# A change to a kernel

A Trainium2 kernel in Tile for eight cores. Each change is traced through the code before it is run; then its result is given, and at the end why.

## The inputs

From the reference program:

~~~python
D_MODEL = 1024
BATCH = 1
SEQ = 512
DEPTH = 2
CTX_LEN = 256
GRID_W = 64
POOL_WIDTH = D_MODEL // 4
POOL_WINDOWS = (2, 4, 8, 16)
POOL_GROUP = POOL_WIDTH // len(POOL_WINDOWS)
SGU_WIDTH = D_MODEL // 4
SGU_HEADS = 4
SGU_HEAD_DIM = SGU_WIDTH // SGU_HEADS
SGU_CHUNK = 128
ATTN_WIDTH = D_MODEL - POOL_WIDTH - SGU_WIDTH
HEAD_DIM = 64
N_HEADS = ATTN_WIDTH // HEAD_DIM
N_KV_HEADS = 2
KV_GROUP = N_HEADS // N_KV_HEADS
KV_WIDTH = N_KV_HEADS * HEAD_DIM
Q_BLOCK = 128
ROPE_THETA = 10000.0
ROPE_AXIS_FREQS = HEAD_DIM // 4
MIX_WIDTH = POOL_WIDTH + SGU_WIDTH + ATTN_WIDTH
OFF_POOL = 0
OFF_U = OFF_POOL + POOL_WIDTH
OFF_V = OFF_U + SGU_WIDTH
OFF_Q = OFF_V + SGU_WIDTH
OFF_K = OFF_Q + ATTN_WIDTH
OFF_VAL = OFF_K + KV_WIDTH
IN_WIDTH = OFF_VAL + KV_WIDTH
N_EXPERTS = 16
EXPERT_FF = D_MODEL
EC_CAPACITY_FACTOR = 2
DN_ALPHA = (2 * DEPTH) ** 0.25
DN_BETA = (8 * DEPTH) ** -0.25
LN_EPS = 1e-6
kernel_name = "hybrid_pool_sgu_gqa_ec_moe_deepnorm"
~~~

The reference program's inputs, by name, type and shape, before any split over the cores:

~~~text
x: bfloat16 [1, 512, 1024]
c: bfloat16 [1, 1024]
ctx: bfloat16 [1, 256, 1024]
c_ctx: bfloat16 [1024]
w_mod: bfloat16 [2, 1024, 6144]
b_mod: bfloat16 [2, 6144]
w_in: bfloat16 [2, 1024, 1536]
pool_w: bfloat16 [2, 4, 64, 64]
pool_scale: bfloat16 [2, 256]
sgu_g: bfloat16 [2, 4, 64]
sgu_w: bfloat16 [2, 4, 128, 128]
sgu_b: bfloat16 [2, 4, 128]
q_g: bfloat16 [2, 64]
k_g: bfloat16 [2, 64]
w_out: bfloat16 [2, 1024, 1024]
ln1_g: bfloat16 [2, 1024]
ln1_b: bfloat16 [2, 1024]
w_router: bfloat16 [2, 1024, 16]
w1: bfloat16 [2, 16, 1024, 1024]
w3: bfloat16 [2, 16, 1024, 1024]
w2: bfloat16 [2, 16, 1024, 1024]
ln2_g: bfloat16 [2, 1024]
ln2_b: bfloat16 [2, 1024]
~~~

## The kernel

This version passes the check below. Parts that the changes do not touch are left out, as marked.

~~~python
import numpy as np
import ml_dtypes
import concourse.bass as bass
import concourse.tile as tile
from concourse import mybir
F32, BF, I32 = mybir.dt.float32, mybir.dt.bfloat16, mybir.dt.int32
ACTF, ALU = mybir.ActivationFunctionType, mybir.AluOpType
AX = mybir.AxisListType
G8 = [list(range(8))]
ALPHA = 4.0 ** 0.25
EPS = 1e-6
ALL = ("core_a", "core_b", "hbm")
def input_shard_spec():
    return {
        "x": (None, ALL, None),
        "ctx": (None, ALL, None),
        "w1": (None, ALL, None, None),
        "w3": (None, ALL, None, None),
        "w2": (None, ALL, None, None),
    }
NB = 1024 + 256 + 96 + 768
def _per_core_consts():
# ... lines 23 to 26 left out
    for c in range(8):
        for nm, L, n, off, ni in (("x", 512, 64, 0, 4), ("c", 256, 32, 1024, 2)):
            b = np.zeros((128, ni, 4, n), np.float32)
            for i in range(ni):
# ... lines 31 to 37 left out
            out[c, :, off:off + ni * 4 * n] = b.reshape(128, -1)
# ... lines 39 to 42 left out
        for i in range(6):
            for j in range(128):
                R, p = j // 16, j % 16
                if i < 4 and R // 2 == c // 2:
                    out[c, (R % 2) * 64 + i * 16 + p, 1376 + i * 128 + j] = 1
                if i >= 4 and R // 4 == c // 4:
                    out[c, (R % 4) * 32 + (i - 4) * 16 + p, 1376 + i * 128 + j] = 1
# ... lines 50 to 68 left out
def kernel(tc, ins, outs):
    nc = tc.nc
    V, S, P, T = nc.vector, nc.scalar, nc.gpsimd, nc.tensor
    pc_np, rope_np = _per_core_consts()
    cb_np, cf_np = _shared_consts()
    pc_d = nc.inline_tensor(pc_np, name="pc_consts")
# ... lines 75 to 82 left out
    pid = nc.partition_id()
    from contextlib import ExitStack
    es = ExitStack()
    with es:
        cp = es.enter_context(tc.sbuf_pool(name="cp", bufs=1))
        ew = es.enter_context(tc.sbuf_pool(name="ew", bufs=6))
        wk = es.enter_context(tc.sbuf_pool(name="wk", bufs=1))
        w2p = es.enter_context(tc.sbuf_pool(name="w2p", bufs=2))
        pb = es.enter_context(tc.psum_pool(name="pb", bufs=2))
        psm = es.enter_context(tc.psum_pool(name="psm", bufs=2))
        ptp = es.enter_context(tc.psum_pool(name="ptp", bufs=2))
        def big():
            return pb.tile([128, 1024], F32, name="big")
        def sm():
            return psm.tile([128, 512], F32, name="sm")
        def tpt():
            return ptp.tile([128, 1024], BF, name="tpt")
        def gather(dst, src, pat, kind="repeat"):
            with tc.collective(replica_groups=G8, shared_outs=[dst], sems=1) as cc:
                (recv,) = cc.sems
                inc = cc.remote_dma_broadcast_einops(dst, src, remote_sem=recv, sizes=({"p": 16} if "(i p)" in pat or "(S p)" in pat or "(R p)" in pat else None), **{kind: pat})
                return cc.wait_inc(recv, inc, acquire=[dst])
        es.enter_context(tc.manual_schedule())
        DEP = mybir.DependencyInfo(mybir.DependencyClass.Sync, mybir.DependencyReason.DATA)
        def ld(out, in_, after=None, **kw):
            d = nc.sync.dma_start(out=out, in_=in_, **kw)
            if after is not None:
                tc.add_manual_dep(d.ins, after.ins.name, DEP, reason="keeps the exchange window free of weight loads")
            return d
# ... lines 112 to 114 left out
        def load_wma(l, after=None):
            src = ins["w_mod"][l, :, bass.ds(pid * 256, 256)].rearrange("(p k) n -> p k n", p=128)
            for h in range(2):
                ld(wm[l][:, 4 * h:4 * h + 4, 0:256], src[:, 4 * h:4 * h + 4, :], after)
        def load_wmb(l, after=None):
            src = ins["w_mod"][l, :, bass.ds(pid * 512 + 2048, 512)].rearrange("(p k) n -> p k n", p=128)
            for h in range(2):
                ld(wm[l][:, 4 * h:4 * h + 4, 256:768], src[:, 4 * h:4 * h + 4, :], after)
        def load_win(l, hb, after=None, hs=range(4)):
            src = ins["w_in"][l].rearrange("(k p) n -> p k n", p=128)
# ... lines 125 to 127 left out
            for h in hs:
                ld(t[:, 2 * h:2 * h + 2, :], src[:, 2 * h:2 * h + 2, hb * 768:(hb + 1) * 768], after)
        def load_wout(l, after=None, parts=(0, 1)):
            if l not in wout:
                wout[l] = ew.tile([128, 8, 1024], BF, name="wout", tag="ew")
            t = wout[l]
            w = ins["w_out"][l]
            for h in range(2):
                if 0 in parts:
                    ld(t[:, 2 * h:2 * h + 2, :], w[h * 256:h * 256 + 256, :].rearrange("(k p) n -> p k n", p=128), after)
            for h in range(2):
                if 1 in parts:
                    ld(t[h * 64:h * 64 + 64, 4:8, :], w[512 + h * 256:768 + h * 256, :].rearrange("(k p) n -> p k n", p=64), after)
        def load_e(l, e, nm, after=None, hs=range(4)):
            if (l, e, nm) not in EW:
                EW[l, e, nm] = ew.tile([128, 8, 1024], BF, name=f"{nm}_{l}_{e}", tag="ew")
            t = EW[l, e, nm]
            src = ins[nm][l, e].rearrange("(k p) n -> p k n", p=128)
            for h in hs:
                ld(t[:, 2 * h:2 * h + 2, :], src[:, 2 * h:2 * h + 2, :], after)
# ... lines 148 to 153 left out
        xin = wk.tile([96, 1024], BF, name="xin", tag="t2k", bufs=2)
        condr = cp.tile([128, 2, 8], BF, name="condr")
        nc.scalar.dma_start(out=condr[:, 0, :], in_=ins["c"][0, :].rearrange("(p k) -> p k", p=128))
        nc.scalar.dma_start(out=condr[:, 1, :], in_=ins["c_ctx"][:].rearrange("(p k) -> p k", p=128))
        ld(xin[0:64, :], ins["x"][0])
        ld(xin[64:96, :], ins["ctx"][0])
# ... lines 160 to 162 left out
        def load_brow(l):
            browt[l] = cp.tile([1, 768], BF, name="brow")
            ld(browt[l][:, 0:256], ins["b_mod"][l:l + 1, bass.ds(pid * 256, 256)])
            ld(browt[l][:, 256:768], ins["b_mod"][l:l + 1, bass.ds(pid * 512 + 2048, 512)])
# ... lines 167 to 171 left out
        nc.gpsimd.dma_start(out=gqk[:, :, 0, :], in_=ins["q_g"][:, :].unsqueeze(0).to_broadcast([96, 2, 64]))
        nc.gpsimd.dma_start(out=gqk[:, :, 1, :], in_=ins["k_g"][:, :].unsqueeze(0).to_broadcast([96, 2, 64]))
        rope = cp.tile([96, 128], F32, name="rope")
        nc.gpsimd.dma_start(out=rope[:], in_=rope_d[bass.ds(pid, 1), :, :].rearrange("o p n -> (o p) n"))
        ownb = cp.tile([96, 1], I32, name="ownb")
        nc.gpsimd.dma_start(out=ownb[:], in_=own_d[bass.ds(pid, 1), :, :].rearrange("o p n -> (o p) n"))
        cf = cp.tile([128, 193], F32, name="cf")
        ident, sel = cb[:, 0:128], cb[:, 128:704].rearrange("p (i m) -> p i m", i=6)
        identf, iota, slot = cf[:, 0:128], cf[:, 128:192], cf[:, 192:193]
        pc = cp.tile([128, NB], BF, name="pc")
        bandx = pc[:, 0:1024].rearrange("p (i g m) -> p i g m", i=4, g=4)
        bandc = pc[:, 1024:1280].rearrange("p (i g m) -> p i g m", i=2, g=4)
        Esel = pc[:, 1280:1376]
        perm = pc[:, 1376:2144].rearrange("p (i j) -> p i j", i=6)
        sgt = cp.tile([96, 2, 256], BF, name="sgt")
        swt = cp.tile([128, 2, 4, 128], BF, name="swt")
        sbt = cp.tile([128, 2, 4], BF, name="sbt")
# ... lines 189 to 203 stand in the diff
            ld(cf[:], cf_d[:, :], a)
        lnp = {}
        def load_ln(l, nms, after=None):
            for nm in nms:
                lnp[l, nm] = wk.tile([96, 1024], BF, name="t" + nm, tag="ln" + nm[-1])
                ld(lnp[l, nm][:], ins[nm][l:l + 1, :].to_broadcast([96, 1024]), after)
        S.preload_act_table_set("natural_log_exp_and_others")
        def warm(n):
            ps = ptp.tile([128, 512], F32, name="warm", tag="tpt")
            for _ in range(n):
                T.matmul(ps[:], onesb[:, 0:128], onesb[:, 0:512], start=True, stop=True)
        warm(10)
        sc1_ = cp.tile([128, 2, 8], F32, name="scond_e")
        V.tensor_scalar(sc1_[:], condr[:], -80.0, None, ALU.max)
        S.activation(sc1_[:], sc1_[:], ACTF.Exp, scale=-1.0)
# ... lines 219 to 223 left out
        V.tensor_copy(scr[:, :, 0:64], scond[:, :, 0:1].to_broadcast([128, 8, 64]))
        V.tensor_copy(scr[:, :, 64:96], scond[:, :, 1:2].to_broadcast([128, 8, 32]))
        mall, mrow, half = {}, {}, {}
        def mod_cols(l):
            ps = big()
            for k in range(8):
                for j in range(2):
                    T.matmul(ps[:, 2 * j:2 * j + 2], wm[l][:, k, j * 128:(j + 1) * 128], scond[:, k, :], start=(k == 0 and j == 0), stop=False)
            for j in range(2):
                T.matmul(ps[:, 2 * j:2 * j + 2], browt[l][0:1, j * 128:(j + 1) * 128], onesb[0:1, 0:2], start=False, stop=(j == 1))
            mine = cp.tile([128, 4], F32, name=f"mmine{l}")
            half["mm", l] = V.tensor_copy(mine[:], ps[:, 0:4])
            ev = cp.tile([128, 8, 4], F32, name=f"mall{l}")
            mall[l] = ev
# ... lines 238 to 248 stand in the diff
        def mod_gather(l):
            t = wk.tile([96, 8, 512], BF, name="modt")
            half["modt", l] = gather(t[:], mrow[l][:], "R p f -> S p R f")
            f = t[:].rearrange("p r n -> p (r n)")
            modt[l] = {nm: f[:, j * 1024:(j + 1) * 1024] for nm, j in (("g1", 0), ("sh2", 1), ("sc2", 2), ("g2", 3))}
        def mod_prep1(l):
            m = mall[l][:].rearrange("p r (j c) -> p (r j) c", c=2)
            SC = wk.tile([128, 8, 96], BF, name="SC")
            SH = wk.tile([128, 8, 96], BF, name="SH")
            for c, lo, n in ((0, 0, 64), (1, 64, 32)):
                V.tensor_scalar(SC[:, :, lo:lo + n], m[:, 8:16, c:c + 1].to_broadcast([128, 8, n]), 1.0, None, ALU.add)
                V.tensor_copy(SH[:, :, lo:lo + n], m[:, 0:8, c:c + 1].to_broadcast([128, 8, n]))
            return SC, SH
        sp = {}
        def prep_rope(l):
            d = sp.setdefault(l, {})
            for nm, g, sc in (("k", 1, 1.0), ("q", 0, 0.125)):
# ... lines 266 to 269 left out
                half["rope", l] = V.scalar_tensor_tensor(B[:, 32:64], rope[:, 96:128], sc, gqk[:, l, g, 0:32], ALU.mult, ALU.mult)
                d["A" + nm], d["B" + nm] = A, B
        def prep_sgu(l):
            d = sp.setdefault(l, {})
            wx = wk.tile([128, 4, 4, 64], BF, name="wx")
            d["wx"] = wx
            pq = sm()
            for h in range(4):
                T.matmul(pq[:, h * 96:(h + 1) * 96], swt[:, l, h, :], Esel, start=True, stop=True)
            wq = wk.tile([128, 4, 96], BF, name="wq")
            S.copy(wq[:].rearrange("p h m -> p (h m)"), pq[:, 0:384])
            yield
            for i0 in range(0, 4, 2):
                px = sm()
                for i in range(2):
                    T.matmul(px[:, i * 256:(i + 1) * 256], perm[:, i0 + i, :], wq[:, :, 0:64], start=True, stop=True)
                S.copy(wx[:, i0:i0 + 2].rearrange("p i h m -> p (i h m)"), px[:])
                yield
            if l == 0:
                wc = wk.tile([128, 2, 4, 32], BF, name="wc")
                pcx = sm()
                for i in range(2):
                    T.matmul(pcx[:, i * 128:(i + 1) * 128], perm[:, 4 + i, :], wq[:, :, 64:96], start=True, stop=True)
                S.copy(wc[:].rearrange("p i h m -> p (i h m)"), pcx[:, 0:256])
                d["wc"] = wc
                yield
# ... lines 296 to 302 left out
        def stats_end(n):
# ... lines 304 to 310 left out
            S.activation(rs[0:n, 0:1], mv[0:n, 2:3], ACTF.Ln, bias=epst[0:n], scale=-1.0)
            S.activation(rs[0:n, 1:2], rs[0:n, 0:1], ACTF.Exp, scale=-0.5)
# ... lines 313 to 319 left out
        HS = (slice(0, 512), slice(512, 1024))
        cur = wk.tile([96, 1024], F32, name="cur")
        def nb_T(mv, rs):
            nb = wk.tile([96, 1024], BF, name="nb", tag="t2k", bufs=2)
# ... lines 324 to 326 left out
            V.tensor_scalar(nb[:, HS[0]], cur[:, HS[0]], mv[:, 0:1], rs, ALU.subtract, ALU.mult)
            S.activation(nb[:, HS[1]], cur[:, HS[1]], ACTF.Identity, bias=nmr[:], scale=rs)
            for k in range(8):
                T.transpose(tp[:, k * 96:(k + 1) * 96], nb[:, k * 128:(k + 1) * 128], ident[0:96, 0:96])
            return tp
        sum_tile()
        for h in range(2):
            V.tensor_scalar(cur[:, HS[h]], xin[:, HS[h]], 1.0, None, ALU.mult, ALU.add, accum_out=sA[0][:, h:h + 1])
            square_half(xin[:, HS[h]], 96, h)
        nxt = stats_end(96)
        mod_cols(0)
# ... lines 338 to 344 stand in the diff
            ni = nt // 16
            d = sp.setdefault(l, {})
            SC, SH = sc_sh
            tp = tp0 if l == 0 else nb_T(*nxt)
            if l == 1:
                warm(5)
            hT = wk.tile([128, 8, 96], BF, name="hT", tag="hT")
            for h in range(2):
                ks = slice(4 * h, 4 * h + 4)
                V.tensor_tensor(hT[:, ks], tp[:, h * 384:(h + 1) * 384].rearrange("p (k t) -> p k t", k=4), SC[:, ks], ALU.mult)
                V.tensor_tensor(hT[:, ks], hT[:, ks], SH[:, ks], ALU.add)
            def zproj(c0, n, nt, pool=sm):
                ps = pool()
                for k in range(8):
                    T.matmul(ps[0:nt, 0:n], hT[:, k, 0:nt], win[l, c0 // 768][:, k, c0 % 768:c0 % 768 + n], start=(k == 0), stop=(k == 7))
                return ps
            def rope_rms(zz, nh, n, nm, outs_):
                sq = wk.tile([96, 8, 64], F32, name="ropesq", tag="u2k", bufs=4)
                S.activation(sq[0:n, 0:nh], zz, ACTF.Square)
                A, B = d["A" + nm], d["B" + nm]
                t1 = wk.tile([96, 8, 64], F32, name="ropet1", tag="u2k", bufs=4)
                t2 = wk.tile([96, 8, 64], F32, name="ropet2", tag="u2k", bufs=4)
                V.tensor_tensor(t1[0:n, 0:nh], zz, A[0:n].unsqueeze(1).to_broadcast([n, nh, 64]), ALU.mult)
                ms = wk.tile([96, 8], F32, name="ropems")
                V.tensor_reduce(ms[0:n, 0:nh], sq[0:n, 0:nh], AX.X, ALU.add)
                S.activation(ms[0:n, 0:nh], ms[0:n, 0:nh], ACTF.Ln, bias=epst[0:n], scale=1.0 / 64)
                S.activation(ms[0:n, 0:nh], ms[0:n, 0:nh], ACTF.Exp, scale=-0.5)
                V.tensor_tensor(t2[0:n, 0:nh, 0:32], zz[:, :, 32:64], B[0:n, 0:32].unsqueeze(1).to_broadcast([n, nh, 32]), ALU.mult)
                V.tensor_tensor(t2[0:n, 0:nh, 32:64], zz[:, :, 0:32], B[0:n, 32:64].unsqueeze(1).to_broadcast([n, nh, 32]), ALU.mult)
                V.tensor_tensor(t1[0:n, 0:nh], t1[0:n, 0:nh], t2[0:n, 0:nh], ALU.add)
                for o, lo, m in outs_:
                    half["rope_out", l] = V.tensor_tensor(o, t1[0:n, lo:lo + m], ms[0:n, lo:lo + m].unsqueeze(2).to_broadcast([n, m, 64]), ALU.mult)
# ... lines 377 to 387 left out
            KT = wk.tile([128, 8, 96], BF, name="KT", tag="KT")
            gather(KT[:], ktm[:], "R p f -> S p R f")
            pps = zproj(0, 256, 96)
            uvps = zproj(256, 512, 96, big)
            gv = wk.tile([96, 4, 64], F32, name="gv", tag="xg")
            gvf = gv[:].rearrange("p a b -> p (a b)")
            qr = wk.tile([96, 4, 2, 64], BF, name="qr")
            rope_rms(qps[0:nt, 0:512].rearrange("p (h d) -> p h d", h=8), 8, nt, "q",
                     [(qr[0:nt, :, g, :], 4 * g, 4) for g in range(2)])
            S.copy(payA[:, 128:384], pps[0:96, 0:256])
# ... lines 398 to 404 stand in the diff
            S.copy(usb[:], uvps[0:96, 0:512])
            gel = wk.tile([96, 512], F32, name="gel", tag="u2k", bufs=4)
            S.activation(gel[:], usb[:], ACTF.Square)
            tqv = tq[:, 0:384].rearrange("p (j t) -> p j t", j=4)
            for g in range(2):
                gs = slice(g * 64, g * 64 + 64)
                V.tensor_copy(qzx[gs, g], tqv[gs, :, 0:64])
            if l == 0:
                for g in range(2):
                    gs = slice(g * 64, g * 64 + 64)
# ... lines 415 to 418 left out
            GV = wk.tile([128, 6, 256], BF, name="GV")
            def vnorm_a():
# ... lines 421 to 425 left out
                S.activation(vrs[:], vmv[:, :, 1], ACTF.Ln, bias=epst[0:96], scale=1.0)
                S.activation(vrs[:], vrs[:], ACTF.Exp, scale=-0.5)
                V.tensor_tensor(gv[:], gv[:], vmv[:, :, 0:1].to_broadcast([96, 4, 64]), ALU.subtract)
            def vnorm_b():
                V.tensor_tensor(gv[:], gv[:], vrs[:].unsqueeze(2).to_broadcast([96, 4, 64]), ALU.mult)
                V.tensor_tensor(payV[:].rearrange("p (a b) -> p a b", a=4), gv[:], sgt[:, l, :].rearrange("p (a b) -> p a b", a=4), ALU.mult)
                half["GV", l] = gather(GV[:], payV[:], "R (i p) f -> S (R p) i f")
# ... lines 433 to 452 left out
            def exp_stage(jb):
# ... lines 454 to 457 left out
                S.activation(pr[:, 0:w], sps[:, 0:w], ACTF.Exp, bias=nm[:], scale=1.0, accum_out=ssum[:, 0:1])
# ... lines 459 to 479 left out
            def pv_stage(jb):
# ... lines 481 to 483 left out
                if g == 0:
                    ops[kind, a] = sm()
                o = ops[kind, a]
                for n, i in enumerate(idx):
                    T.matmul(o[gs, 0:128], GA[:, i, gs], pT[:, n * 128:(n + 1) * 128], start=(n == 0), stop=(n == len(idx) - 1))
# ... lines 489 to 497 left out
            def pool1():
                dps = sm()
                for g in range(4):
                    gl, gh = g % 2, g // 2
                    for i0, n_i, lo, n in segs:
                        band = bandx if i0 == 0 else bandc
                        for i in range(n_i):
                            T.matmul(dps[gl * 64:gl * 64 + 64, gh * 96 + lo:gh * 96 + lo + n],
                                          GA[:, i0 + i, 128 + g * 64:192 + g * 64], band[:, i, g, :], start=(i == 0), stop=(i == n_i - 1))
                V.tensor_copy(dT[:, :, 0:nt], dps[:, 0:192].rearrange("p (a t) -> p a t", a=2)[:, :, 0:nt])
            def pool2():
                pps2 = sm()
                for g in range(4):
                    gl, gh = g % 2, g // 2
                    gs = slice(gl * 64, gl * 64 + 64)
                    T.matmul(pps2[gs, gh * 96:gh * 96 + nt], poolwt[gs, l, gh, :], dT[gs, gh, 0:nt], start=True, stop=True)
                for gh in range(2):
                    S.activation(poolT[:, gh, 0:nt], pps2[:, gh * 96:gh * 96 + nt], ACTF.Copy, scale=d["psf"][:, gh:gh + 1])
            def sgu():
                mps = sm()
                for h in range(4):
                    hl, hh = h % 2, h // 2
                    gs = slice(hl * 64, hl * 64 + 64)
                    for i0, n_i, lo, n in segs:
                        wt = d["wx"] if i0 == 0 else d["wc"]
                        for i in range(n_i):
                            T.matmul(mps[gs, hh * 96 + lo:hh * 96 + lo + n], GV[:, i0 + i, h * 64:h * 64 + 64], wt[:, i, h, :],
                                          start=(i == 0), stop=False)
                        T.matmul(mps[gs, hh * 96 + lo:hh * 96 + lo + n], sbt[:, l, h:h + 1].to_broadcast([128, 64]), Esel[:, lo:lo + n], start=False, stop=True)
                V.tensor_tensor(sguT[:, :, 0:nt], mps[:, 0:192].rearrange("p (a t) -> p a t", a=2)[:, :, 0:nt], uT[:, :, 0:nt], ALU.mult)
            yst = {}
            def proj(kks, hs=(0, 1)):
                if "y" not in yst:
                    yst["y"] = [big(), big()]
                lts = [poolT[:, 0, 0:nt], poolT[:, 1, 0:nt], sguT[:, 0, 0:nt], sguT[:, 1, 0:nt]] + [attnT[:, j, 0:nt] for j in range(4)]
                for h in hs:
                    for kk in kks:
# ... lines 535 to 554 stand in the diff
                tu = tpt()
                for j in range(2):
                    T.transpose(tu[:, j * 96:j * 96 + nt], gu[0:nt, j * 128:(j + 1) * 128], ident[0:nt, 0:nt])
                S.copy(uT[:, :, 0:nt], tu[:, 0:192].rearrange("p (j t) -> p j t", j=2)[:, :, 0:nt])
            J = len(jobs)
            for n, jb in enumerate(jobs):
                if n + 2 < J:
                    s_stage(jobs[n + 2])
# ... lines 563 to 568 stand in the diff
                if n + 2 < J:
                    exp_stage(jobs[n + 2])
# ... lines 571 to 612 stand in the diff
                    proj(range(0, 6))
                    pv_stage(jb)
            for h in range(2):
                proj(range(6, 8), (h,))
            r = wk.tile([96, 1024], F32, name="r")
            def norm_out(lg, lb, outs_, stats=True, HS=HS):
                mv, rs = stats_end(nt)
                if stats:
                    sum_tile()
                for h in range(2):
                    V.scalar_tensor_tensor(r[0:nt, HS[h]], r[0:nt, HS[h]], mv[0:nt, 0:1], lnp[l, lg][0:nt, HS[h]], ALU.subtract, ALU.mult)
                for h in range(2):
                    V.scalar_tensor_tensor(outs_[h], r[0:nt, HS[h]], rs[0:nt], lnp[l, lb][0:nt, HS[h]], ALU.mult, ALU.add,
# ... lines 626 to 631 left out
            for h in range(2):
                V.tensor_tensor(r[0:nt, HS[h]], yps[h][0:nt, 0:512], modt[l]["g1"][0:nt, HS[h]], ALU.mult)
            for h in range(2):
                V.scalar_tensor_tensor(r[0:nt, HS[h]], cur[0:nt, HS[h]], ALPHA, r[0:nt, HS[h]], ALU.mult, ALU.add, accum_out=sA[0][0:nt, h:h + 1])
                square_half(r[0:nt, HS[h]], nt, h)
            V.tensor_scalar(modt[l]["sc2"], modt[l]["sc2"], 1.0, None, ALU.add)
            for h in norm_out("ln1_g", "ln1_b", [cur[0:nt, HS[h]] for h in range(2)]):
                pass
            mv, rs = stats_end(nt)
            h2 = wk.tile([96, 1024], BF, name="h2", tag="t2k", bufs=2)
            tmp = r
            tp = tpt()
            h2T = wk.tile([128, 8, 96], BF, name="h2T", tag="hT")
            for h in range(2):
                V.scalar_tensor_tensor(tmp[0:nt, HS[h]], cur[0:nt, HS[h]], mv[0:nt, 0:1], modt[l]["sc2"][0:nt, HS[h]], ALU.subtract, ALU.mult)
            for h in range(2):
                V.scalar_tensor_tensor(h2[0:nt, HS[h]], tmp[0:nt, HS[h]], rs[0:nt], modt[l]["sh2"][0:nt, HS[h]], ALU.mult, ALU.add)
# ... lines 649 to 654 stand in the diff
            lm = wk.tile([96, 1], F32, name="lm")
            V.tensor_reduce(lm[0:nt], lps[0:nt, 0:16], AX.X, ALU.max, negate=True)
            aff = wk.tile([96, 16], F32, name="aff")
            ls = wk.tile([96, 2], F32, name="ls")
            S.activation(aff[0:nt], lps[0:nt, 0:16], ACTF.Exp, bias=lm[0:nt], scale=1.0, accum_out=ls[0:nt, 0:1])
            V.reciprocal(ls[0:nt, 1:2], ls[0:nt, 0:1])
            V.tensor_scalar(aff[0:nt], aff[0:nt], ls[0:nt, 1:2], 1e-30, ALU.mult, ALU.max)
            affi = aff[:].bitcast(I32)
# ... lines 663 to 671 stand in the diff
            for e in range(2):
                for i in range(4):
                    T.transpose(rowx[e][:, i * 128:(i + 1) * 128], key[:, i, e:e + 1].to_broadcast([128, 128]), identf)
            if l == 0:
                rowc = [big(), big()]
                for e in range(2):
                    for i in range(2):
                        T.transpose(rowc[e][:, i * 128:(i + 1) * 128], key[:, 4 + i, e:e + 1].to_broadcast([128, 128]), identf)
            rank = [wk.tile([128, 6], F32, name=f"rank{e}") for e in range(2)]
            jk = w2p.tile([128, 768], BF, name="jk", tag="prob")
            jk2 = w2p.tile([128, 768], BF, name="jk2", tag="pn")
            for i in range(ni):
                row = rowx if i < 4 else rowc
                w = 512 if i < 4 else 256
                V.tensor_scalar(jk[:, 0:w], row[0][:, 0:w], key[:, i, 0:1], None, ALU.is_gt, ALU.add, accum_out=rank[0][:, i:i + 1])
                S.activation(jk2[:, 0:w], row[1][:, 0:w], ACTF.Sign, bias=nkey[:, i, 1:2], scale=1.0, accum_out=rank[1][:, i:i + 1])
# ... lines 688 to 692 left out
            for e in range(2):
                V.tensor_tensor(Sx[:, :, e, :], iota.unsqueeze(1).to_broadcast([128, 4, 64]), rank[e][:, 0:4].unsqueeze(2).to_broadcast([128, 4, 64]), ALU.is_equal)
                if l == 0:
                    V.tensor_tensor(Sc[:, :, e, :], iota[:, 0:32].unsqueeze(1).to_broadcast([128, 2, 32]), rank[e][:, 4:6].unsqueeze(2).to_broadcast([128, 2, 32]), ALU.is_equal)
            warm(10)
            xg = wk.tile([128, 8, 2, 96], BF, name="xg", tag="xg")
            if l == 0:
                cps = big()
                for k in range(8):
                    for i in range(2):
                        T.matmul(cps[:, k * 64:(k + 1) * 64], nall[:, 4 + i, k * 128:(k + 1) * 128], Sc[:, i].rearrange("p e r -> p (e r)"),
                                 start=(i == 0), stop=(i == 1))
                V.tensor_copy(xg[:, :, :, 64:96], cps[:, 0:512].rearrange("p (k e r) -> p k e r", k=8, e=2))
            for kh in range(2):
                xps = sm()
                for k in range(4):
                    for i in range(4):
                        T.matmul(xps[:, k * 128:(k + 1) * 128], nall[:, i, (4 * kh + k) * 128:(4 * kh + k + 1) * 128], Sx[:, i].rearrange("p e r -> p (e r)"),
                                 start=(i == 0), stop=(i == 3))
# ... lines 712 to 727 stand in the diff
                    V.tensor_copy(rkb[:, 0:ni, e], rank[e][:, 0:ni])
                ts_ = tpt()
                T.transpose(ts_[0:2 * ni, 0:128], rkb[:, 0:ni].rearrange("p i e -> p (i e)"), ident)
                rkT = wk.tile([12, 128], BF, name="rkT")
                S.copy(rkT[0:2 * ni], ts_[0:2 * ni, 0:128])
                ownr = wk.tile([12, 8, 16], BF, name="ownr")
                gather(ownr[0:2 * ni], rkT[0:2 * ni], "R q (S p) -> S q R p", "rearrange")
                keyb = wk.tile([128, 6, 2], BF, name="keyb")
                V.tensor_copy(keyb[:, 0:ni], key[:, 0:ni])
                gps = sm()
# ... lines 738 to 747 left out
            for e in range(2):
                for hb in range(2):
                    hp = big()
                    for o, nm in ((0, "w1"), (512, "w3")):
# ... lines 752 to 761 left out
                    S.activation(sl[:, :, 0:nt], sl[:, :, 0:nt], ACTF.Exp, scale=-1.0)
                    S.activation(sl[:, :, 0:nt], sl[:, :, 0:nt], ACTF.Ln, bias=onef[:], scale=1.0)
                    S.activation(sl[:, :, 0:nt], sl[:, :, 0:nt], ACTF.Exp, scale=-1.0)
                    V.tensor_tensor(sl[:, :, 0:nt], v1, sl[:, :, 0:nt], ALU.mult)
                    V.tensor_tensor(hid[e][:, hb * 4:hb * 4 + 4, 0:nt], sl[:, :, 0:nt], v3, ALU.mult)
                    if l == 0 and (e, hb) == (0, 0):
                        prep_rope(1)
            g2 = modt[l]["g2"]
            yp = {}
            pat = dict(repeat="R p f -> S p R f")
            if l == 0:
                load_win(1, 1, a)
                Y = [wk.tile([96, 1024], BF, name=f"Y{e}", tag="u2k", bufs=4) for e in range(2)]
# ... lines 775 to 788 stand in the diff
                for e in range(2):
                    for i in range(ni):
                        q = 2 * i + e
                        if l == 0:
                            ps_, o = (slice(0, 64), e * 512 + i * 128) if i < 4 else (slice(64, 96), e * 512 + i * 128 - 512)
                        else:
                            ps_, o = slice(e * 64, e * 64 + 64), i * 128
                        T.matmul(rb[ps_, o:o + 128], ident[0:2 * ni, q:q + 1].to_broadcast([2 * ni, ps_.stop - ps_.start]),
                                 ownr[0:2 * ni].rearrange("q r p -> q (r p)"), start=True, stop=True)
                blocks = [(slice(0, 64), e, 4, 0) for e in range(2)] + [(slice(64, 96), e, 2, 64) for e in range(2)] if l == 0 else [(slice(0, 128), 0, 4, 0)]
# ... lines 799 to 801 left out
            def combine(h, e, Yt, **se):
                for R in range(8):
                    T.matmul(mps2[h][0:nt, 0:512], own1h[:, e, R, 0:nt] if l else own1h[0:96, e, R, :], Yt(R),
                             start=(R == 0 and se["start"]), stop=(R == 7 and se["stop"]))
            def residual(h):
                V.scalar_tensor_tensor(r[0:nt, HS[h]], cur[0:nt, HS[h]], ALPHA, mps2[h][0:nt, 0:512], ALU.mult, ALU.add, accum_out=sA[0][0:nt, h:h + 1])
                square_half(r[0:nt, HS[h]], nt, h)
            sum_tile()
            down(0, 0)
            if l == 0:
                down(1, 0)
                scale(0, 0)
                scale(1, 0)
                own_slots()
                down(0, 1)
                scale(0, 1)
                ev1 = mod_cols(1)
                down(1, 1)
                scale(1, 1)
                outs_y = [Yg0[:], Yg1[:, 0], Yg1[:, 1], ev1[0][:]]
                srcs = [Y[0][:], Y[1][:, HS[0]], Y[1][:, HS[1]], ev1[1][:]]
                with tc.collective(replica_groups=G8, shared_outs=outs_y, sems=4) as cc:
                    inc = [0] * 4
                    def send(n):
                        inc[n] = cc.remote_dma_broadcast_einops(outs_y[n], srcs[n], remote_sem=cc.sems[n], **pat)
                    def arrive(n):
                        return cc.wait_inc(cc.sems[n], inc[n], acquire=[outs_y[n]])
# ... lines 829 to 835 left out
                    half["rec", l] = arrive(2)
                for _ in prep_sgu(1):
                    pass
                sc_sh = mod_prep1(1)
                mps2 = [big(), big()]
                for h in range(2):
                    combine(h, 0, lambda R: Yg0[:, R, HS[h]], start=True, stop=False)
                for h in range(2):
                    combine(h, 1, lambda R: Yg1[:, h, R, :], start=False, stop=True)
                    residual(h)
            else:
# ... lines 847 to 861 stand in the diff
                    residual(h)
            if l == 0:
                a = half["rec", 0]
                load_wmb(1, a)
                wout[1] = ew.tile([128, 8, 1024], BF, name="wout", tag="ew")
                load_win(1, 0, a)
                mr = mod_rows(1)
                load_wout(1, a)
                load_ln(1, ("ln1_g", "ln1_b"), a)
                for h in norm_out("ln2_g", "ln2_b", [cur[0:nt, HS[h]] for h in range(2)]):
                    pass
                nxt = stats_end(96)
                mr()
                mod_gather(1)
                warm(14)
            else:
                fin = wk.tile([64, 1024], BF, name="fin", tag="t2k", bufs=2)
# ... lines 879 to 882 left out
                for h in norm_out("ln2_g", "ln2_b", [fin[0:nt, c] for c in CUT], stats=False, HS=CUT):
                    gather(oa[h], fin[:, CUT[h]], "R (p i) f -> S (R p) i f")
                for h in range(2):
                    nc.sync.dma_start(out=ov[:, :, CUT[h]], in_=oa[h])
~~~

## The check

Each version is built for the chip and then run in the instruction-level simulator with its race detector on. The run must end, and the outputs must be finite and agree with the reference within bounds. A version can fail by a data race, a semaphore race, a deadlock, NaN or inf, wrong values, a read of memory that it has not written, or a refusal by the build. The simulator fills memory that was never written with NaN and refuses most reads of bytes that still belong to an earlier tile. Tile gives a tile its slot at its first write; tiles of one tag take their slots in the order in which the code first writes them, while other ready work may be reordered; a deadlock over slots is found when the kernel is built. The race detector takes semaphore waits and drains, with what follows from them, as order. Queue order serves between TensorE's matmuls and transposes, except in the row-tile case below; on another engine it does not order a compute instruction's write after an earlier compute instruction's read, whatever the distance. It also counts as data races, when nothing orders them, two engines on one PSUM bank and 32-partition quadrant, reads included; two matmuls from different row tiles of one tiling mode into one bank and quadrant; and two Pool instructions in which different Q7 cores both read or both write the same 16 partitions, the cores being counted from each operand's start partition. A wait on an engine's compute instruction covers its earlier compute instructions. Most reads of SBUF or PSUM bytes last written under another tensor's name are refused, padding included.

## Change 1, to the kernel above

~~~diff
--- before.py
+++ after.py
@@ -189,15 +189,15 @@
         poolwt = cp.tile([128, 2, 2, 64], BF, name="poolwt")
         pst = cp.tile([128, 2, 2], BF, name="pst")
         wrt = cp.tile([128, 2, 8, 16], BF, name="wrt")
-        def load_params():
-            ld(pc[:], pc_d[bass.ds(pid, 1), :, :].rearrange("o p n -> (o p) n"))
-            ld(sgt[:], ins["sgu_g"][:, :, :].rearrange("l h d -> l (h d)").unsqueeze(0).to_broadcast([96, 2, 256]))
-            ld(swt[:], ins["sgu_w"][:, :, :, :].rearrange("l h p q -> p l h q"))
-            ld(sbt[:], ins["sgu_b"][:, :, :].rearrange("l h p -> p l h"), allow_slow_non_contiguous=True)
+        def load_params(a):
+            ld(pc[:], pc_d[bass.ds(pid, 1), :, :].rearrange("o p n -> (o p) n"), a)
+            ld(sgt[:], ins["sgu_g"][:, :, :].rearrange("l h d -> l (h d)").unsqueeze(0).to_broadcast([96, 2, 256]), a)
+            ld(swt[:], ins["sgu_w"][:, :, :, :].rearrange("l h p q -> p l h q"), a)
+            ld(sbt[:], ins["sgu_b"][:, :, :].rearrange("l h p -> p l h"), a, allow_slow_non_contiguous=True)
             for gl in range(2):
                 for l in range(2):
-                    ld(poolwt[gl * 64:gl * 64 + 64, l, :, :], ins["pool_w"][l].rearrange("(gh gl) c o -> gl c gh o", gl=2)[gl])
-            ld(pst[:], ins["pool_scale"][:, :].rearrange("l (k p) -> p l k", p=128), allow_slow_non_contiguous=True)
+                    ld(poolwt[gl * 64:gl * 64 + 64, l, :, :], ins["pool_w"][l].rearrange("(gh gl) c o -> gl c gh o", gl=2)[gl], a)
+            ld(pst[:], ins["pool_scale"][:, :].rearrange("l (k p) -> p l k", p=128), a, allow_slow_non_contiguous=True)
         def load_params2(a):
             for l in range(2):
                 ld(wrt[:, l], ins["w_router"][l].rearrange("(k p) e -> p k e", p=128), a)
@@ -238,11 +238,14 @@
             if l == 0:
                 gather(ev[:], mine[:], "R p f -> S p R f")
             return ev, mine
-        def mod_rows(l):
-            mrow[l] = wk.tile([96, 512], BF, name="mrow")
-            ps = sm()
-            for k in range(8):
+        def mod_rows(l, part=None, ps=None):
+            if part in (None, 0):
+                mrow[l] = wk.tile([96, 512], BF, name="mrow")
+                ps = sm()
+            for k in {None: range(8), 0: range(4), 1: range(4, 8)}[part]:
                 T.matmul(ps[0:96, 0:512], scr[:, k, :], wm[l][:, k, 256:768], start=(k == 0), stop=False)
+            if part == 0:
+                return ps
             T.matmul(ps[0:96, 0:512], onesb[0:1, 0:96], browt[l][0:1, 256:768], start=False, stop=True)
             return lambda: S.copy(mrow[l][:], ps[0:96, 0:512])
         modt = {}
@@ -338,7 +341,7 @@
         tp0 = nb_T(*nxt)
         prep_rope(0)
         load_win(0, 0, half["rope", 0])
-        load_params()
+        load_wmb(0)
         sc_sh = mod_prep1(0)
         for l in range(2):
             nt = 96 if l == 0 else 64
@@ -398,7 +401,13 @@
             usb = wk.tile([96, 512], F32, name="usb", tag="u2k", bufs=4)
             GA = wk.tile([128, 6, 384], BF, name="GA", tag="b12")
             half["GA", l] = gather(GA[:], payA[:], "R (i p) f -> S (R p) i f")
-            warm(3)
+            if l == 0:
+                load_params(half["rope_out", 0])
+                load_params2(half["rope_out", 0])
+                load_ln(0, ("ln1_g", "ln1_b"), half["rope_out", 0])
+                mps0 = mod_rows(0, 0)
+            else:
+                warm(3)
             tq = tpt()
             for j in range(4):
                 T.transpose(tq[:, j * 96:j * 96 + nt], qr[0:nt, j].rearrange("p g d -> p (g d)"), ident[0:nt, 0:nt])
@@ -535,20 +544,23 @@
                         T.matmul(yst["y"][h][0:nt, 0:512], lts[kk], wout[l][:, kk, HS[h]], start=(kk == 0), stop=(kk == 7))
             s_stage(jobs[0])
             s_stage(jobs[1])
-            warm(4)
+            if l == 0:
+                mr0 = mod_rows(0, 1, mps0)
+            else:
+                warm(4)
             red_stage(jobs[0])
             exp_stage(jobs[0])
             red_stage(jobs[1])
             exp_stage(jobs[1])
+            if l == 0:
+                mr0()
+                mod_gather(0)
             V.scalar_tensor_tensor(gel[:], gel[:], 22.363855, usb[:], ALU.add, ALU.mult)
             V.tensor_scalar(gel[:], gel[:], -600.0, None, ALU.max)
-            d["psf"] = wk.tile([128, 2], F32, name="psf")
-            V.tensor_copy(d["psf"][:], pst[:, l, :])
             pn_stage(jobs[0])
             S.activation(gel[:], gel[:], ACTF.Exp, scale=-0.0713548162726)
             S.activation(gel[:], gel[:], ACTF.Ln, bias=onef[0:96], scale=1.0)
             S.activation(gel[:], gel[:], ACTF.Exp, scale=-1.0)
-            pool1()
             gu = wk.tile([96, 256], BF, name="gu")
             uT = wk.tile([128, 2, 96], BF, name="uT")
             def u_T():
@@ -563,6 +575,23 @@
                 t_stage(jb)
                 if n + 2 < J:
                     red_stage(jobs[n + 2])
+                if n == 1:
+                    vnorm_b()
+                    psg = prep_sgu(0) if l == 0 else iter(())
+                    a = half["GA", l]
+                    if l == 0:
+                        a = half["GV", l]
+                        load_wout(0, a)
+                        load_e(0, 0, "w1", a)
+                        load_e(0, 0, "w3", a)
+                        load_e(0, 1, "w1", a)
+                        load_e(0, 1, "w3", a, (0,))
+                    else:
+                        load_e(1, 0, "w1", a)
+                        a = half["GV", l]
+                        load_e(l, 0, "w3", a)
+                        load_e(l, 1, "w1", a)
+                        load_e(l, 1, "w3", a)
                 pt_stage(jb, V if n % 3 == 2 else S)
                 if n + 1 < J:
                     pn_stage(jobs[n + 1])
@@ -571,42 +600,19 @@
                 if n == 0:
                     vnorm_a()
                     V.tensor_tensor(gu[:], usb[:, 0:256], gel[:, 0:256], ALU.mult)
-                    vnorm_b()
-                    psg = prep_sgu(0) if l == 0 else iter(())
-                if n == 0:
-                    a = half["GA", l]
-                    if l == 0:
-                        load_params2(half["rope_out", 0])
-                        load_ln(0, ("ln1_g", "ln1_b"), half["rope_out", 0])
-                        load_wmb(0, a)
-                        load_wout(0, a, (0,))
-                    else:
-                        load_e(1, 0, "w1", a)
-                    a = half["GV", l]
-                    if l == 0:
-                        load_wout(0, a, (1,))
-                        load_e(0, 0, "w1", a, (0, 1))
-                    else:
-                        load_e(l, 0, "w3", a)
-                        load_e(l, 1, "w1", a)
-                        load_e(l, 1, "w3", a)
-                if n == 1 and l == 0:
-                    mr0()
-                    mod_gather(0)
-                    a = half["modt", l]
-                    load_e(0, 0, "w1", a, (2, 3))
-                    load_e(0, 0, "w3", a)
-                    load_e(0, 1, "w1", a)
+                    pool1()
                 if n >= 1:
                     pv_stage(jobs[n - 1])
-                if n == 0:
+                if n == 1:
+                    d["psf"] = wk.tile([128, 2], F32, name="psf")
+                    V.tensor_copy(d["psf"][:], pst[:, l, :])
                     pool2()
-                if n == 1:
                     u_T()
-                next(psg, None)
-                if n == 0 and l == 0:
-                    warm(6)
-                    mr0 = mod_rows(0)
+                    next(psg, None)
+                if n >= 1:
+                    next(psg, None)
+                if l == 1 and n < 2:
+                    warm(4)
                 if n == J - 2:
                     sgu()
                 if n == J - 1:
@@ -649,6 +655,7 @@
                 for k in range(4 * h, 4 * h + 4):
                     T.transpose(tp[:, k * 96:k * 96 + nt], h2[0:nt, k * 128:(k + 1) * 128], ident[0:nt, 0:nt])
                 S.copy(h2T[:, 4 * h:4 * h + 4, 0:nt], tp[:, h * 384:(h + 1) * 384].rearrange("p (k t) -> p k t", k=4)[:, :, 0:nt])
+            load_ln(l, ("ln2_g", "ln2_b"))
             lps = sm()
             for k in range(8):
                 T.matmul(lps[0:nt, 0:16], h2T[:, k, 0:nt], wrt[:, l, k, :], start=(k == 0), stop=(k == 7))
@@ -663,9 +670,15 @@
             V.tensor_scalar(affi[0:nt], affi[0:nt], -512, None, ALU.bitwise_and)
             V.tensor_tensor(affi[0:nt], affi[0:nt], ownb[0:nt].to_broadcast([nt, 16]), ALU.bitwise_or)
             key = wk.tile([128, 6, 2], F32, name="key")
-            gather(key[:, 0:ni], aff[0:nt], "R (i p) (S e) -> S (R p) i e", "rearrange")
             nall = wk.tile([128, 6, 1024], BF, name="nall", tag="b12")
-            half["nall", l] = gather(nall[:, 0:ni], h2[0:nt], "R (i p) f -> S (R p) i f")
+            outs_n = [nall[:, 0:ni, HS[0]], key[:, 0:ni], nall[:, 0:ni, HS[1]]]
+            with tc.collective(replica_groups=G8, shared_outs=outs_n, sems=3) as cc:
+                tok = dict(repeat="R (i p) f -> S (R p) i f", sizes={"p": 16})
+                inc = [cc.remote_dma_broadcast_einops(outs_n[0], h2[0:nt, HS[0]], remote_sem=cc.sems[0], **tok),
+                       cc.remote_dma_broadcast_einops(outs_n[1], aff[0:nt], remote_sem=cc.sems[1], rearrange="R (i p) (S e) -> S (R p) i e", sizes={"p": 16}),
+                       cc.remote_dma_broadcast_einops(outs_n[2], h2[0:nt, HS[1]], remote_sem=cc.sems[2], **tok)]
+                for n in (1, 0, 2):
+                    half["nall", l] = cc.wait_inc(cc.sems[n], inc[n], acquire=[outs_n[n]])
             nkey = wk.tile([128, 6, 2], F32, name="nkey")
             V.tensor_scalar(nkey[:, 0:ni], key[:, 0:ni], -1.0, None, ALU.mult)
             rowx = [sm(), sm()]
@@ -712,16 +725,13 @@
                 (S.copy if kh == 0 else V.tensor_copy)(xg[:, 4 * kh:4 * kh + 4, :, 0:64], xps[:, :].rearrange("p (k e r) -> p k e r", k=4, e=2))
             a = half["nall", l]
             if l == 0:
-                load_e(l, 1, "w3", a)
+                load_e(l, 1, "w3", a, (1, 2, 3))
                 alloc_wm(1)
             load_e(l, 0, "w2", a)
             load_e(l, 1, "w2", a)
             if l == 0:
                 load_wma(1, a)
                 load_brow(1)
-            load_ln(l, ("ln2_g", "ln2_b"), a)
-            if l == 0:
-                pass
             def gates():
                 rkb = wk.tile([128, 6, 2], BF, name="rkb")
                 for e in range(2):
@@ -775,14 +785,14 @@
                 Yg0 = ew.tile([96, 8, 1024], BF, name="Yg0", tag="ew", padded_shape=[128, 8, 1024])
                 Yg1 = ew.tile([96, 2, 8, 512], BF, name="Yg1", tag="ew", padded_shape=[128, 2, 8, 512])
             else:
-                Y = [wk.tile([128, 512], BF, name=f"Yx{h}", tag="u2k", bufs=4) for h in range(2)]
+                Y = wk.tile([128, 1024], BF, name="Yx", tag="u2k", bufs=4)
                 Yg = ew.tile([128, 2, 8, 512], BF, name="Yg", tag="ew")
             def down(h, e):
                 yp[h, e] = sm()
                 for f in range(8):
                     T.matmul(yp[h, e][0:nt, 0:512], hid[e][:, f, 0:nt], EW[l, e, "w2"][:, f, HS[h]], start=(f == 0), stop=(f == 7))
             def scale(h, e):
-                o = Y[e][0:96, HS[h]] if l == 0 else Y[h][e * 64:e * 64 + 64, :]
+                o = Y[e][0:96, HS[h]] if l == 0 else Y[e * 64:e * 64 + 64, HS[h]]
                 V.scalar_tensor_tensor(o, yp[h, e][0:nt, 0:512], gate[0:nt, e:e + 1], g2[0:nt, HS[h]], ALU.mult, ALU.mult)
             def own_slots():
                 rb = big()
@@ -847,15 +857,17 @@
                 own_slots()
                 down(1, 0)
                 scale(0, 0)
+                scale(1, 0)
                 down(0, 1)
-                scale(1, 0)
                 scale(0, 1)
                 down(1, 1)
                 scale(1, 1)
-                with tc.collective(replica_groups=G8, shared_outs=[Yg[:, 0], Yg[:, 1]], sems=2) as cc:
-                    inc = [cc.remote_dma_broadcast_einops(Yg[:, h], Y[h][:], remote_sem=cc.sems[h], **pat) for h in range(2)]
-                    for h in range(2):
-                        cc.wait_inc(cc.sems[h], inc[h], acquire=[Yg[:, h]])
+                outs_y = [Yg[0:64, 0], Yg[0:64, 1], Yg[64:128, 0], Yg[64:128, 1]]
+                with tc.collective(replica_groups=G8, shared_outs=outs_y, sems=4) as cc:
+                    inc = [cc.remote_dma_broadcast_einops(outs_y[n], Y[n // 2 * 64:n // 2 * 64 + 64, HS[n % 2]], remote_sem=cc.sems[n], **pat) for n in range(4)]
+                    for n in (0, 2, 1, 3):
+                        cc.wait_inc(cc.sems[n], inc[n], acquire=[outs_y[n]])
+                warm(6)
                 mps2 = [big(), big()]
                 for h in range(2):
                     combine(h, 0, lambda R: Yg[:, h, R, :], start=True, stop=True)
~~~

### Trace

1. The hunks, in order.
 - `load_params(a)`: its DMAs into pc, sgt, swt, sbt, poolwt and pst gain a dependency.
 - `mod_rows(l, part, ps)`: can be split into k 0..3 and k 4..7 over one `sm` bank.
 - Layer 0 head: `load_wmb(0)` replaces `load_params()`.
 - After the GA gather in layer 0: both parameter loads, ln1 and `mod_rows(0, 0)` replace `warm(3)`.
 - Before the job loop: `mod_rows(0, 1, mps0)`, `mr0()`, `mod_gather(0)`; psf and `pool1` leave.
 - Loop: `vnorm_b`, psg and weight loads go to n = 1 before `pt_stage`; `pool1` at n = 0; psf, `pool2`, `u_T` and two `next(psg)` at n = 1; `warm(4)` for layer 1.
 - `load_ln` of ln2 moves up to the router.
 - key and nall share one collective with three semaphores; nall is split by column halves.
 - `load_e(0,1,"w3")` is split (0,) and (1,2,3).
 - Layer 1: one Y tile [128,1024]; four sends on four semaphores; scale order; `warm(6)`.

2. Does any printed read of a parameter now precede its load? pc is read through bandx/bandc in `pool1` (n = 0), and through Esel and perm in `prep_sgu` (n = 1) and `sgu`. sgt is read in `vnorm_b` (n = 1), swt in `prep_sgu`, sbt in `sgu`, poolwt in `pool2`, and pst by `V.tensor_copy(d["psf"][:], pst[:, l, :])` at n = 1. All follow `load_params(half["rope_out", 0])`, which the code writes before the loop. Whether a left-out stage reads pc earlier is not shown. `half["rope_out", 0]` is set by the q `rope_rms`, a few lines before. The positional `a` meets `ld(out, in_, after=None, **kw)`, and the sbt keyword still passes. Closed.

3. Is the split accumulation right? Part 0 makes mrow and ps, then runs k = 0,1,2,3 with `start` only at k = 0, and returns ps. Part 1 gets mps0, runs k = 4..7 with `start=False`, then the bias row with `stop=True`. The call for layer 1 has part None, `range(8)`, and both tiles are made. `start` clears bits only over its own bank, as the Trainium skill's PSUM page states, so the intervening matmuls in other banks leave the partial sum alone. One `sm` tile is 512 fp32, exactly a bank. wm[0] columns 256:768 are written by `load_wmb(0)`, earlier in code; browt[0] is already read by `mod_cols(0)`. Values are right.

4. Can mps0 starve psm, which has two slots? Before it come kvps and pps. kvps is released by `rope_rms`, pps by `S.copy(payA...)`; neither needs mps0. While mps0 is open, `s_stage(jobs[0])` and `s_stage(jobs[1])` run. Their allocation is left out, but `exp_stage` reads `sps[:, 0:w]` and a layer-0 score row over x and ctx is up to 768 wide, which cannot fit an `sm` tile; that points to `big`. Then part 1 closes the group and `mr0()` evacuates before the loop, so `dps` in `pool1` at n = 0 finds a slot. No cycle appears in printed lines; the residual is s_stage's hidden allocation.

5. Trip n = 1 for psm: `pv_stage(jobs[0])` opens ops (g = 0). Then `pps2` takes the other slot and S evacuates it; then pq, evacuated to wq; then px, evacuated to wx. Each evacuation needs only earlier work: psf from V, wq from S. Trip n = 2 runs `pv_stage(jobs[1])` and one more `next`. One slot beside ops suffices throughout. Closed.

6. Does the generator still finish in time? Old: one `next` each trip, J-1 calls by the `sgu()` at n = J-2. New: two at n = 1, then one each for n = 2..J-2, giving 2 + (J-3) = J-1. The counts agree. psg is bound at n = 1 before its first use, and n = 0 never touches it. For layer 1 it is an empty iterator. `pool2` at n = 1 follows `pool1` at n = 0; `u_T` follows gu from n = 0; `sgu` at J-2 follows `u_T` as before.

7. Exchange order: KT, GA, modt, GV instead of KT, GA, GV, modt. Could one core wait on a message that another has yet to send behind its own wait? All eight cores run the same order. modt's payload needs wm[0], scr and the first two exp stages; none needs GV. GV needs `vnorm_a` and `vnorm_b`, after modt in every core. No cycle.

8. ew slots. The n = 1 loads write wout0, w1_00, w3_00, w1_01 and w3_01 (first quarter) in that order. Both win tiles have had all their `zproj` reads by then, and wm[0]'s last read is part 1, before the loop. If wm is in ew (`alloc_wm` is left out), three slots are free at once plus three releasing: five live, wm1 the sixth. w2_0 follows wout0's release after `proj`, and w2_1 follows w1_00. Neither is needed by the compute that releases its slot, so the sync queue drains. Quarters (0,) and (1,2,3) cover w3_01. In layer 1 the same four tiles load at n = 1, into slots of Yg0, Yg1, wm1 and win, all finished or finishing independently.

9. ln2 on the single-buffer tags lng and lnb: the new `load_ln` stands after `norm_out("ln1_g", ...)` has been iterated to the end. Its reader is `norm_out("ln2_g", ...)` later. The order of first writes per tag stays ln1, ln2, ln1, ln2. The DMA's slot wait carries the order against V's reads.

10. key and nall: destinations nall[:, 0:ni, 0:512], key[:, 0:ni], nall[:, 0:ni, 512:1024]. With nt = 96, ni = 6, p = 16: source [96,512] becomes [(8·16), 6, 512]; aff [96,16] gives S = 8, e = 2, so [128,6,2]. With nt = 64, ni = 4. Each message has its own semaphore, and the waits 1, 0, 2 acquire the matching `outs_n[n]`. Could a later send fill an earlier wait? No, `cc.sems[n]` pairs with `inc[n]`. `half["nall", l]` ends as the wait for n = 2. Readers of nall come after all three acquires. nall shares b12 with GA, whose reads end before h2 exists.

11. Layer-1 Y: `scale(h, e)` writes Y[e*64:e*64+64, HS[h]], output quadrant 0 or 2, with yp from PSUM and one SBUF tensor g2. That is legal, and the bytes per partition are 2 KiB, equal to the [96,512] fp32 tiles of the tag. Send n: source rows n//2*64, columns HS[n%2]: (e,h) = (0,0),(0,1),(1,0),(1,1), matching outs_y in order. [64,512] becomes [64,8,512]. After waits 0,2,1,3 all 128 partitions of both halves have landed, and `combine` reads Yg[:, h, R, :].
 - yp slots: down(0,0) and down(1,0) fill two; scale(0,0) and scale(1,0) free them before down(0,1) and down(1,1). Fine.
 - The added `warm` calls write an unread tpt tile; two ptp slots rotate and copies release them.

12. PSUM collisions and Pool overlaps: mps0 is read by S only after part 1, through a tracked dependency, and its bank holds no second tile. No new Pool compute is printed. Closed.

13. Weighing: no printed line shows a missing writer, swapped index, unmatched increment or slot cycle. The riskiest new access is mps0 held open across two score stages with two psm slots; the 768-wide score row and the `mr0()` before the loop close it, apart from the hidden allocation. Second is the four-way partition-split send at start partition 64, whose shapes agree. The forecast is a pass.

Verdict before the run: it passes the check (chance of passing: 77 in 100).

### Result

The version passed the check.

## Why change 1 passed

A near version read memory that it had not written, or went out of bounds:

~~~text
concourse.bass_interp.WorkerFailure: Worker process crashed during simulation: 2 (exit code 1), 3 (exit code 1), 4 (exit code 1), 5 (exit code 1), 6 (exit code 1), 7 (exit code 1), 8 (exit code 1)
Worker 2 raised RuntimeError: Attempt to read data for sbuf tensor pc_157 (id: 19) accessed memory that's uninitialized
(The other workers' errors are in this exception's `raised`, and on stderr.)
~~~

From that version to this one:

~~~diff
--- before.py
+++ after.py
@@ -403,4 +403,7 @@
             half["GA", l] = gather(GA[:], payA[:], "R (i p) f -> S (R p) i f")
             if l == 0:
+                load_params(half["rope_out", 0])
+                load_params2(half["rope_out", 0])
+                load_ln(0, ("ln1_g", "ln1_b"), half["rope_out", 0])
                 mps0 = mod_rows(0, 0)
             else:
@@ -578,7 +581,4 @@
                     a = half["GA", l]
                     if l == 0:
-                        load_params(half["rope_out", 0])
-                        load_params2(half["rope_out", 0])
-                        load_ln(0, ("ln1_g", "ln1_b"), half["rope_out", 0])
                         a = half["GV", l]
                         load_wout(0, a)
~~~

The load of `pc` could most easily have broken the kernel. The change takes `load_params()` out from before the layer loop (`load_wmb(0)` stands there now) and must write it again before the first reader in code order.

The near version called `load_params(half["rope_out", 0])` in the `if n == 1:` block. By then trip n = 0 has already traced `pool1()`, whose matmuls take `bandx` or `bandc`, views of `pc`, as moving operand. A read traced before its tile's writer has no writer to depend on, and the simulator found `pc_157` "uninitialized". The message names the tensor but not the instruction; among the printed lines only `pool1` reads `pc` before that load.

In this version the three calls stand directly after the GA gather, before `mps0 = mod_rows(0, 0)`. The writes to `pc` are therefore traced before `pool1()` at n = 0, and before `Esel` and `perm` in `prep_sgu`; Tile makes those reads wait for the DMA. The other parameters are read later still: `sgt` in `vnorm_b`, and `pst` and `poolwt` in the n == 1 block. The argument `a` only delays the loads until `rope_out` is written, which the code places earlier.

The deciding rule, no read of unwritten memory, comes from the check and the message; Tile makes a read depend only on writes that stand before it in the code.

On a chip. No chip run of this version is shown, and a pass in the simulator leaves that open.

The trace in hindsight. Step 2 decided it: it placed `load_params` before the loop and `pool1` at n = 0, the very order the near version broke. Step 13 ranked `mps0` as the riskiest access, but the near run shows that the place of the parameter loads was the tighter margin. Step 11 is loose: "copies release them" does not hold for the added `warm` tiles, which no copy reads; their last matmul ends their use. Step 8 misnames the sixth `ew` tile: a slot is given at the first write, and the first printed write to `wm1` is `load_wma(1, a)`, after both `w2` loads. Unless the left-out `alloc_wm` writes, `w2_0` is the sixth tile, `w2_1` follows `wout0`, and `wm1` follows `w1_00`; its conclusion stands, since no release among these waits for a later tile. Recounted and right: J-1 `next` calls, four sends matched to `outs_y`. Steps 4 (score tiles in `big`), 5 (`ops` tiles in use) and 8 (`wm` in `ew`) rested partly on left-out lines; the pass settles that these caused no build deadlock. It also settles step 2's doubt over a hidden earlier reader of `pc`.

To carry over. When a change delays parameter loads into a later phase, list every view of each loaded tile and check that the load is written in the code before the first trip that reads any of them, including loop stages that the same change moves.
